# A change to a kernel

A Trainium2 kernel in raw Bass. Each change is traced through the code before it is run; then its result is given, and at the end why.

## The inputs

From the reference program:

~~~python
D_MODEL = 1024
BATCH = 1
SEQ = 512
DEPTH = 2
DEC_BATCH = 1
DEC_SEQ = 256
PAST_LEN = 128
GRID_W = 64
EPS = 1e-6
GLA_HEADS = 4
GLA_KEY_DIM = D_MODEL // 2
GLA_VALUE_DIM = D_MODEL
GLA_DK = GLA_KEY_DIM // GLA_HEADS
GLA_DV = GLA_VALUE_DIM // GLA_HEADS
GATE_RANK = 16
GATE_NORMALIZER = 16.0
GLA_CHUNK = 64
ATT_HEAD_DIM = 64
ATT_Q_HEADS = D_MODEL // ATT_HEAD_DIM
ATT_KV_HEADS = 4
ATT_GROUP = ATT_Q_HEADS // ATT_KV_HEADS
ATT_Q_DIM = ATT_Q_HEADS * ATT_HEAD_DIM
ATT_KV_DIM = ATT_KV_HEADS * ATT_HEAD_DIM
ROPE_AXIS_DIM = ATT_HEAD_DIM // 2
ROPE_THETA = 10000.0
Q_BLOCK = 128
IN_SIZES = (GLA_KEY_DIM, GLA_KEY_DIM, GLA_VALUE_DIM, GATE_RANK, GATE_RANK, GLA_VALUE_DIM,
            ATT_Q_DIM, ATT_KV_DIM, ATT_KV_DIM, ATT_Q_DIM, D_MODEL, D_MODEL)
IN_DIM = sum(IN_SIZES)
kernel_name = 'hybrid_gla_axial_gqa_encoder'
_drawn_inputs = setup_inputs
def setup_inputs(seed: int = 0) -> dict:
    key = jax.random.key(seed)
    ks = jax.random.split(key, 16)
    f32 = jnp.float32
    nrm = lambda k, shape, s: jax.random.normal(k, shape, f32) * s
    return {
        'x_prompt': nrm(ks[0], (BATCH, SEQ, D_MODEL), 1.0),
        'x_sample': nrm(ks[1], (DEC_BATCH, DEC_SEQ, D_MODEL), 1.0),
        'norm_g': 1.0 + nrm(ks[2], (DEPTH, D_MODEL), 0.02),
        'w_in': nrm(ks[3], (DEPTH, D_MODEL, IN_DIM), D_MODEL ** -0.5),
        'w_gate_f': nrm(ks[4], (DEPTH, GATE_RANK, GLA_KEY_DIM), GATE_RANK ** -0.5),
        'b_gate_f': nrm(ks[5], (DEPTH, GLA_KEY_DIM), 0.1),
        'w_gate_b': nrm(ks[6], (DEPTH, GATE_RANK, GLA_KEY_DIM), GATE_RANK ** -0.5),
        'b_gate_b': nrm(ks[7], (DEPTH, GLA_KEY_DIM), 0.1),
        'gla_norm_g': 1.0 + nrm(ks[8], (DEPTH, GLA_DV), 0.02),
        'q_norm_g': 1.0 + nrm(ks[9], (DEPTH, ATT_HEAD_DIM), 0.02),
        'k_norm_g': 1.0 + nrm(ks[10], (DEPTH, ATT_HEAD_DIM), 0.02),
        'w_branch_a': nrm(ks[11], (DEPTH, GLA_VALUE_DIM, D_MODEL), GLA_VALUE_DIM ** -0.5),
        'w_branch_b': nrm(ks[12], (DEPTH, ATT_Q_DIM, D_MODEL), ATT_Q_DIM ** -0.5),
        'w_out': nrm(ks[13], (DEPTH, D_MODEL, D_MODEL), D_MODEL ** -0.5),
        'final_norm_g': 1.0 + nrm(ks[14], (D_MODEL,), 0.02),
    }
def setup_inputs(seed=0):
    import zlib
    import numpy as np
    out = dict(_drawn_inputs(seed))
    spreads = {}
    factors = {'norm_g': 2.878,
     'b_gate_f': 3.768,
     'b_gate_b': 4.066,
     'gla_norm_g': 6.425,
     'q_norm_g': 8.0,
     'k_norm_g': 8.0,
     'final_norm_g': 2.877}
    for name, (base, spread) in spreads.items():
        noise = np.random.default_rng([zlib.crc32(name.encode()), seed]).standard_normal(out[name].shape)
        drawn = base * np.exp(spread * noise) if base else spread * noise
        out[name] = __import__('jax').numpy.asarray(drawn.astype(out[name].dtype))
    for name, factor in factors.items():
        out[name] = (out[name] * factor).astype(out[name].dtype)
    return out
~~~

## The kernel

This version passes the check below. Parts that the changes do not touch are left out, as marked.

~~~python
from contextlib import contextmanager
import numpy as np
import concourse.bass as bass
from concourse import mybir
F32 = mybir.dt.float32
F32R = mybir.dt.float32r
U8 = mybir.dt.uint8
ALU = mybir.AluOpType
ACT = mybir.ActivationFunctionType
AX = mybir.AxisListType
P = 128
D = 1024
KT = D // P
SEQS = (512, 256)
TOK = sum(SEQS)
NT = TOK // P
NTP = SEQS[0] // P
NH = NT // 2
DEPTH = 2
EPS = 1e-6
HALF = 512
FH = TOK // 2
# ... lines 23 to 36 left out
C_QKV, C_GATES, C_ZA, C_QB, C_ZB, C_MA, C_MB = 0, 2048, 2080, 3104, 4640, 5664, 6688
RING = 4
SKEW = 3
# ... lines 40 to 48 stand in the diff
        n = last - at_step
        done += [first + -(-(tiles - first) * (i + 1) // n) for i in range(n)]
        at_step, first = last, tiles
# ... lines 52 to 74 stand in the diff
R_W = R_ACT + 2 * KT * TOK * 4
R_V = R_W + 3 * RING * HALF * 4
R_M = R_V + NT * D * 4
R_O = R_M + NT * D * 4
R_G = R_O + 2 * KT * TOK * 4
R_S = R_G + NT * HALF * 4
ROW = TOK * 4
PER_TURN = {
# ... lines 83 to 94 left out
    "tensor gla v": {
        "w_lo_done": 8, "drained": 6},
# ... lines 97 to 131 left out
class Counts:
# ... lines 133 to 138 left out
    def skip(self, name, by):
        self.base.setdefault(name, self.start.get(name, 0))
        self.n[name] = self.n.get(name, 0) + by
    def peek(self, name, more):
        self.skip(name, 0)
        return self.base[name] + (self.n[name] + more)
    @contextmanager
    def repeat(self, times, loop):
        per = PER_TURN.get(f"{self.who} {loop}", {})
        with self.eng.Fori(0, times) as i:
            for name in per:
                self.skip(name, 0)
            base, n = dict(self.base), dict(self.n)
            for name, by in per.items():
                self.base[name] = base[name] + n[name] + i * by
                self.n[name] = 0
            yield i
            found = {}
            for name in self.n:
                by = self.n[name] - (0 if name in per else n.get(name, 0))
                if by:
                    found[name] = by
            if found != per:
                WRONG[f"{self.who} {loop}"] = found
        for name in self.n:
            self.base[name] = base.get(name, self.start.get(name, 0))
            self.n[name] = n.get(name, 0) + times * found.get(name, 0)
class Semaphores:
    def __init__(self, nc):
        sem = nc.alloc_semaphore
# ... lines 169 to 172 left out
        self.passed = sem("passed")
        self.w_hi_done = sem("w_hi_done")
        self.w_lo_done = sem("w_lo_done")
        self.w_used = sem("w_used")
        self.gemm_ready = sem("gemm_ready")
        self.drained = sem("drained")
        self.bg_free = sem("bg_free")
        self.bg_done = sem("bg_done")
        self.stored = sem("stored")
        self.sil_ready = sem("sil_ready")
        self.sil_used = sem("sil_used")
        self.va_normed = sem("va_normed")
# ... lines 185 to 222 left out
        self.o_read = sem("o_read")
# ... lines 224 to 253 left out
def trunk(nc, x_prompt, x_sample, norm_g, w_in, w_gate_f, b_gate_f, w_gate_b, b_gate_b, gla_norm_g,
          q_norm_g, k_norm_g, w_branch_a, w_branch_b, w_out, final_norm_g,
          identity, masks, rope_cos, rope_sin, y_prompt, y_sample):
    def sb(name, shape, offset, dtype=F32):
        return nc.alloc_sbuf_tensor_at(name, shape, dtype, offset=offset)
    def view(t, start, *dims):
        row = 1
        for n in t.shape[1:]:
            row *= n
        return bass.AP(t, start, [[row, P]] + [list(d) for d in dims])
# ... lines 264 to 271 left out
    act_hi = sb("act_hi", [P, KT, TOK], R_ACT, F32R)
    act_lo = sb("act_lo", [P, KT, TOK], R_ACT + KT * ROW, F32R)
    w_raw = sb("w_raw", [P, RING, HALF], R_W)
    w_hi = sb("w_hi", [P, RING, HALF], R_W + RING * HALF * 4, F32R)
    w_lo = sb("w_lo", [P, RING, HALF], R_W + 2 * RING * HALF * 4, F32R)
    va = sb("va", [P, NT, D], R_V)
    qk_t = sb("qk_t", [P, GH, 2, TOK], R_M)
    q = sb("q", [P, NT, D], R_M)
    ma = sb("ma", [P, NT, D], R_ACT)
# ... lines 281 to 288 stand in the diff
                for i, at in enumerate((R_ACT + KT * ROW, R_ACT))]
    g_row = sb("g_row", [P, D], R_G)
    hn = sb("hn", [P, NH, D], R_V)
# ... lines 292 to 333 left out
    ps = nc.alloc_psum_tensor("ps", [P, 8 * HALF], F32)
    def bank(b, n=HALF):
        return ps[:, b * HALF:b * HALF + n]
# ... lines 337 to 351 left out
    def phase_end(eng, at, own, free=False):
# ... lines 353 to 366 left out
    with nc.Block() as block:
        @block.sync
        def _(sp):
# ... lines 370 to 377 left out
            def load_group(w, layer, col, width=HALF, blocks=KT):
                ld = w.shape[2]
                for k in range(blocks):
                    sp.wait_ge(s.w_lo_done, at("w_lo_done"))
                    src = bass.AP(w.tensor, layer * (D * ld) + col + k * P * ld, [[ld, P], [1, width]])
                    sp.dma_start(w_raw[:, k % RING, 0:width], src).then_inc(s.w_slot[k % RING], 16)
            def load_output(layer):
                for _ in range(2):
                    for i in range(2 * KT):
                        sp.wait_ge(s.w_lo_done, at("w_lo_done"))
                        src = bass.AP(w_out.tensor, layer * (D * D) + i % 2 * HALF + i // 2 * P * D, [[D, P], [1, HALF]])
                        sp.dma_start(w_raw[:, i % RING, :], src).then_inc(s.w_slot[i % RING], 16)
            for layer in range(DEPTH):
                load_group(w_in, layer, C_QKV)
                if layer == 0:
# ... lines 393 to 408 stand in the diff
                load_output(layer)
            for t in range(NT):
                dst, i = tile_of(y_prompt, y_sample, t)
# ... lines 412 to 415 left out
        def _(pe):
            at = Counts("tensor", pe, w_lo_done=RING, drained=8, pt_lo_ready=2, o_drained=1)
            mm = nc.tensor.matmul
            def three_passes(out, s_hi, s_lo, m_hi, m_lo, first, last):
                mm(out, s_hi, m_hi, start=first, stop=False)
                mm(out, s_hi, m_lo, start=False, stop=False)
                return mm(out, s_lo, m_hi, start=False, stop=last)
            def gemm_tokens(a_hi, a_lo, turns=None, first=0, half_free=True):
                for k in range(KT):
                    pe.wait_ge(s.w_lo_done, at("w_lo_done"))
                    if k == KT // 2 and not half_free:
                        pe.wait_ge(s.turn_free, at.peek("turn_free", 2))
                    for t in range(NT):
                        if k == 0:
                            pe.wait_ge(s.drained, at.peek("drained", t + 1 - NT))
                        tok = slice(t * P, (t + 1) * P)
                        last = three_passes(bank(t), a_hi(k)[:, tok], a_lo(k)[:, tok], w_hi[:, k % RING, :],
                                            w_lo[:, k % RING, :], k == 0, k == KT - 1)
                        if k == KT - 1:
                            last.then_inc(s.gemm_ready, 1)
                        if turns and first <= k < first + 3 and t in (2, NT - 1) and (k, t) != (KT - 1, NT - 1):
# ... lines 437 to 460 stand in the diff
                    pe.wait_ge(s.gate_w, at("gate_w"))
                tok = slice(half * FH, (half + 1) * FH)
                for k in range(KT):
                    mm(bank(b, FH), gw[:, k, :], act_hi[:, k, tok], start=(k == 0), stop=False)
                    last = mm(bank(b, FH), gw[:, k, :], act_lo[:, k, tok], start=False, stop=(k == KT - 1))
                last.then_inc(s.gemm_ready, 1)
                at.skip("drained", 1)
            def gemm_features_half(half, banks, behind, turns):
                tok = slice(half * FH, (half + 1) * FH)
                for k in range(KT):
                    pe.wait_ge(s.w_lo_done, at("w_lo_done"))
                    for c in range(4):
                        if k == 0:
                            pe.wait_ge(s.drained, at.peek("drained", c + 1 - behind))
# ... lines 475 to 479 left out
                    (last if k < KT - 1 else pe.drain()).then_inc(s.w_used, 1)
                    turns(k)
                at.skip("drained", 4)
            def gemm_output(first, banks, free, turns):
                for i in range(2 * KT):
                    k, c = divmod(i, 2)
                    pe.wait_ge(s.w_lo_done, at("w_lo_done"))
                    if first == 0 and k == KT // 2 and c == 0:
                        pe.wait_ge(s.turn_free, at.peek("turn_free", 2))
                    for n in range(NH):
# ... lines 490 to 492 left out
                        tok = slice((first + n) * P, (first + n + 1) * P)
# ... lines 494 to 504 left out
            def gemm_features():
                for k in range(KT):
                    pe.wait_ge(s.w_lo_done, at("w_lo_done"))
                    for b in range(8):
# ... lines 509 to 511 left out
                        tok = slice(b % 2 * FH, (b % 2 + 1) * FH)
# ... lines 513 to 576 left out
            def attention_group():
# ... lines 578 to 601 left out
                def turn_p(n):
                    pe.wait_ge(s.exp_done, at("exp_done"))
                    pe.wait_ge(s.pt_lo_ready, at.peek("pt_lo_ready", -1))
# ... lines 605 to 611 left out
                def values(n):
# ... lines 613 to 615 left out
                    pe.wait_ge(s.pt_lo_ready, at.peek("pt_lo_ready", 0))
                    pe.wait_ge(s.o_summed, at("o_summed"))
                    pe.wait_ge(s.o_drained, at.peek("o_drained", 0))
                    nk, key, hi, lo = (4, 0, pt_hi, pt_lo) if u < NTP else (2, NTP, ps_hi, ps_lo)
                    for j in range(nk):
                        both = view(v_hl, (key + j) * 3 * DH + h % 2 * DH, (1, 2 * DH))
                        mm(ps[:, 3 * HALF:3 * HALF + 2 * P], both, hi[:, j, :], start=(j == 0), stop=False)
                        last = mm(ps[:, 3 * HALF:3 * HALF + 2 * P], both, lo[:, j, :], start=False, stop=(j == nk - 1))
                    last.then_inc(s.pv_done, 1)
                def turn_out(tiles, b):
# ... lines 626 to 649 stand in the diff
                    if n + 2 < total and n % UNITS != 1:
                        scores(n + 2)
                    if n % UNITS in (1, 2) and h < GROUP:
                        pe.wait_ge(s.pt_lo_ready, at.peek("pt_lo_ready", 0))
# ... lines 654 to 669 left out
            pe.sem_inc(s.w_used, RING)
# ... lines 671 to 674 left out
            for layer in range(DEPTH):
# ... lines 676 to 687 left out
                pe.wait_ge(s.drained, at.peek("drained", 0))
# ... lines 689 to 691 left out
                pe.sem_inc(s.passed, 1)
                with at.repeat(GH - 1, "gla head") as h:
                    gla_levels(h, GLA_DONE, True)
                    pe.wait_ge(s.gate_used, at("gate_used", 2))
                    gla_values(h)
# ... lines 697 to 708 stand in the diff
                pe.wait_ge(s.o_drained, at.peek("o_drained", 0))
                pe.wait_ge(s.bg_free, at.peek("bg_free", 3))
                o_parts = (lambda k: o_hi[:, k, :]), (lambda k: o_lo[:, k, :])
                b_parts = [lambda k, part=part: b_turned[k // (KT // 2)][part][:, k % (KT // 2), :] for part in range(2)]
                for t in range(NT):
                    half_of(va, 0)(t)
                pe.wait_ge(s.turn_free, at.peek("turn_free", 2))
# ... lines 716 to 718 left out
                pe.wait_ge(s.turn_free, at.peek("turn_free", 2))
                gemm_tokens(*b_parts, half_of(q, 1), half_free=False)
                gemm_tokens(*b_parts, merged_step(0), first=1)
                pe.wait_ge(s.turn_free, at.peek("turn_free", 2))
# ... lines 723 to 732 left out
        def _(act):
            at = Counts("scalar", act, drained=8, bg_free=3)
            act.sem_inc(s.bg_free, 3)
            act.sem_inc(s.o_read, 2)
            act.sem_inc(s.stored, 16)
            A = nc.scalar.activation
            def split(k, width=HALF):
                slot = (k + SKEW) % RING
                act.wait_ge(s.w_slot[slot], at(f"w_slot{slot}", 16))
                act.wait_ge(s.w_used, at("w_used"))
                A(w_hi[:, slot, 0:width], w_raw[:, slot, 0:width], ACT.Copy).then_inc(s.w_hi_done, 1)
            def gate_weights():
                act.wait_ge(s.gate_w_in, at("gate_w_in", 16))
                A(view(gw, 0, (P, KT), (GR, 3), (1, GR)), view(gw_raw, 0, (GR, KT), (0, 3), (1, GR)), ACT.Copy).then_inc(s.gate_w_hi, 1)
            def load_norm(g, start, layer):
                act.dma_start(g_row[:], rows_of(g, start, D)).then_inc(s.g_in, 16)
                if layer < DEPTH:
# ... lines 750 to 774 stand in the diff
                act.wait_ge(s.stat_v, at("stat_v"))
                A(of[:, 2, first:first + n], of[:, 1, first:first + n], ACT.Sqrt).then_inc(s.stat_root, 1)
            def sum_squares(t):
                for half in range(2):
                    last = A(hn[:, t % NH, half * HALF:(half + 1) * HALF], x[:, t, half * HALF:(half + 1) * HALF], ACT.Square,
# ... lines 780 to 782 left out
            def turn_hi(dst, m, t, k0=0, base=6):
                act.wait_ge(s.turned, at("turned"))
                A(dst[:, k0:k0 + 4, t * P:(t + 1) * P],
                  ps[:, (base + m % 2) * HALF:(base + 1 + m % 2) * HALF].rearrange("p (a b) -> p a b", a=4), ACT.Copy).then_inc(s.turn_hi, 1)
            def skip_banks(n):
                at.skip("gemm_ready", n)
                at.skip("drained", n)
# ... lines 790 to 810 left out
            def copy_k(h):
                A(view(scaled, 2 * TOK, (TOK, 3), (1, TOK)), view(qk_t, h * (2 * TOK) + TOK, (0, 3), (1, TOK)), ACT.Copy).then_inc(s.k_ready, 1)
            def merge_k(n):
# ... lines 814 to 816 left out
                A(scaled[:, 4, 0:width], view(scaled, 2 * TOK, (2 * span, width // (2 * span)), (TOK + span, 2), (1, span)), ACT.Copy).then_inc(s.k_ready, 1)
            def fetch_qk(n):
# ... lines 819 to 823 left out
                if n == 1:
                    act.wait_ge(s.totals, at.peek("totals", 1))
# ... lines 826 to 832 left out
                if 2 <= n < 7:
                    c = n - 2
                    src = view(q, c * BGW, (D, NT), (1, BGW)) if c < 4 else view(kv, 0, (HALF, NT), (1, BGW))
                    act.wait_ge(s.sq_used, at("sq_used"))
                    A(view_ps(2 * HALF, (BGW, NT), (1, BGW)), src, ACT.Square).then_inc(s.sq_ready, 1)
# ... lines 838 to 844 stand in the diff
                        act.wait_ge(s.totals, at.peek("totals", 1))
                        gate_magnitudes()
                    if more and n == GATE_STEP + 2:
# ... lines 848 to 854 stand in the diff
                        gate_decays()
                    if not more and n < 8:
                        fetch_qk(n)
                at.skip("totals", NMASK)
                if not more:
                    rsqrt_seed(NSTAT, st_qk)
                act.wait_ge(s.prod, at("prod", GLA_STEPS))
            def gla_out(h):
                act.wait_ge(s.gla_o, at("gla_o"))
                A(view(va, h * GV, (D, NT), (1, GV)), view_ps(2 * HALF, (GV, NT), (1, GV)), ACT.Copy, scale=GK ** -0.5).then_inc(s.act_chain, 1)
# ... lines 865 to 871 left out
                act.drain().then_inc(s.o_read, 1)
            def attention_group(g):
# ... lines 874 to 881 left out
                def copy_pt(n):
                    act.wait_ge(s.pr_turned, at("pr_turned"))
                    if n >= 2 and n % UNITS in (0, 2):
                        act.wait_ge(s.pv_done, at.peek("pv_done", pairs_before(n) - (n % UNITS == 0)))
                    elif n > UNITS and n % UNITS == 4:
                        act.wait_ge(s.pv_done, at.peek("pv_done", pairs_before(n - UNITS) + 1))
                    A(p_turned(n, False), bank(pt_bank(n)), ACT.Copy).then_inc(s.pt_hi_ready, 1)
                def copy_low(n):
                    h = n // UNITS
                    act.wait_ge(s.pv_done, at.peek("pv_done", pairs_before(n) + 1))
                    act.wait_ge(s.o_summed, at("o_summed"))
                    to, of = (slice(0, DH), slice(DH, P)) if h % 2 == 0 else (slice(DH, P), slice(0, DH))
                    A(o_low[to, :], ps[of, 3 * HALF:3 * HALF + 2 * P], ACT.Copy).then_inc(s.o_low_ready, 1)
                splits_done = 0
                def splits_at(n):
# ... lines 897 to 903 stand in the diff
                        act.wait_ge(s.stored, at("stored", 16))
                    if b < 2:
                        act.wait_ge(s.bg_done, at("bg_done"))
                    else:
                        act.wait_ge(s.w_used, at.peek("w_used", (half + 1) * KT + 1 - splits_done))
# ... lines 909 to 915 stand in the diff
                exp_scores(0)
                splits_at(-1)
# ... lines 918 to 944 left out
            for layer in range(DEPTH):
                if layer > 0:
                    skip_banks(2 * NH)
                    for t in range(NH):
                        act.wait_ge(s.drained, at.peek("drained", t + 1 - NH))
# ... lines 950 to 962 left out
                for d, b_gate in enumerate((b_gate_f, b_gate_b)):
                    for h in range(GH):
                        param(bg[:, d, h:h + 1], bass.AP(b_gate.tensor, layer * (GH * GK) + h * GK, [[1, P], [1, 1]]))
                with at.repeat(4, "gla projections"):
                    splits()
# ... lines 968 to 1008 stand in the diff
                for t in range(NT):
                    turn_hi(o_hi, t, t)
                    if t < 4:
                        fetch(zb, J_ZB + t, t * BGW, D, 1, s.zb_in)
                for k in range(KT):
# ... lines 1014 to 1021 left out
                    if 2 <= k < 6:
                        some = view(zb, (k - 2) // 2 * HALF + k % 2 * (NT // 2) * D, (D, NT // 2), (1, HALF))
                        A(some, some, ACT.Silu).then_inc(s.zb_ready, 1)
# ... lines 1025 to 1030 left out
                    if k >= 6:
                        some = view(ma, k % 2 * (NT // 2) * D, (D, NT // 2), (1, HALF))
                        A(some, some, ACT.Sigmoid).then_inc(s.sig_ready, 1)
# ... lines 1034 to 1096 left out
        def _(pool):
            at = Counts("gpsimd", pool)
            G = nc.gpsimd
            def split(k, width=HALF):
                slot = (k + SKEW) % RING
                pool.wait_ge(s.w_hi_done, at("w_hi_done"))
                G.tensor_tensor(w_lo[:, slot, 0:width], w_raw[:, slot, 0:width],
                                                  w_hi[:, slot, 0:width].bitcast(F32), ALU.subtract).then_inc(s.w_lo_done, 1)
# ... lines 1105 to 1113 left out
            def gla_fix(h):
# ... lines 1115 to 1117 left out
                pool.sem_inc(s.passed, 1)
# ... lines 1119 to 1122 left out
            def gla_levels(h, start, more):
                for n in range(GLA_STEPS):
                    if more and n == 1:
                        pool.wait_ge(s.gate_exp, at("gate_exp"))
# ... lines 1127 to 1133 stand in the diff
                src, row = (q, t * D + part * HALF) if part < 2 else (kv, t * HALF)
                if n == 0:
                    pool.wait_ge(s.tables, at("tables"))
                    pool.wait_ge(s.qkv_in, at("qkv_in", 6 * 16))
                pool.wait_ge(s.rot2_free, at("rot2_free"))
                for half in range(2):
                    last = G.tensor_tensor(
# ... lines 1141 to 1145 left out
            def attention_group(g):
                pool.wait_ge(s.group_free, at("group_free"))
                pool.sem_inc(s.passed, 1)
                def stage_q(h):
# ... lines 1150 to 1154 left out
                    pool.sem_inc(s.passed, 1)
                    G.tensor_tensor(q_st[:, :, 1, :], q_src,
                                    q_st[:, :, 0, :].bitcast(F32), ALU.subtract).then_inc(s.q_staged, 1)
                def split_values():
                    pool.wait_ge(s.group_free, at("group_free"))
                    pool.sem_inc(s.passed, 1)
# ... lines 1161 to 1164 left out
                    pool.sem_inc(s.passed, 1)
# ... lines 1166 to 1169 left out
                for i in range(BG_BLOCKS):
                    if i == 1:
                        split_values()
# ... lines 1173 to 1179 stand in the diff
            G.memset(wg[:], 0.0).then_inc(s.wg_clear, 1)
            gate_weights()
            for k in range(SKEW):
                split(k - SKEW)
            for layer in range(DEPTH):
                splits()
                with at.repeat(4, "gla projections"):
                    splits()
                pool.wait_ge(s.param, at("param", (8 + 2 * GH) * 16))
                pool.sem_inc(s.passed, 1)
# ... lines 1190 to 1206 stand in the diff
                    attention_group(g)
                with at.repeat(4, "groups"):
                    splits()
                ahead = layer + 1 < DEPTH
# ... lines 1211 to 1220 left out
        def _(dve):
# ... lines 1222 to 1272 left out
            def rank_gates(half):
                dve.wait_ge(s.gemm_ready, at("gemm_ready"))
                tok = slice(half * FH, (half + 1) * FH)
# ... lines 1276 to 1370 left out
            def merge(g, add):
                m = mb if add else ma
                dve.wait_ge(s.sig_ready, at("sig_ready", 2))
                for t in range(NT):
# ... lines 1375 to 1377 left out
                    if add:
                        V.tensor_tensor(sig, bank(t), sig, ALU.mult).then_inc(s.drained, 1)
                        dve.wait_ge(s.drained, at("drained"))
                        V.tensor_tensor(out, out, sig, ALU.add).then_inc(s.merged_ready, 1)
                    else:
                        V.tensor_tensor(out, bank(t), sig, ALU.mult).then_inc(s.drained, 1)
                        at.skip("drained", 1)
# ... lines 1385 to 1395 left out
            def square_sums(c):
                dve.wait_ge(s.sq_ready, at("sq_ready"))
                out = view(st_qk, c * GROUP, (AH, NT), (1, GROUP)) if c < KVH else view(st_qk, NT * AH, (KVH, NT), (1, KVH))
                V.tensor_reduce(out, view_ps(2 * HALF, (BGW, NT), (DH, GROUP), (1, DH)), AX.X, ALU.add).then_inc(s.sq_used, 1)
            def value_norms(c):
                for t in range(NT):
# ... lines 1402 to 1411 stand in the diff
                heads = 8 if part < 2 else KVH
                src, row = (q, t * D + part * HALF) if part < 2 else (kv, t * HALF)
                stat = t * AH + part * 8 if part < 2 else NT * AH + t * KVH
# ... lines 1415 to 1424 left out
            def attention_group(g):
                def stack_q(h, first, b):
                    dve.wait_ge(s.q_turned, at("q_turned"))
                    start, n = (0, 4 * P) if first else (4 * P, 2 * P)
                    V.tensor_copy(q_hl[:, h % 2, start:start + n], bank(b, n)).then_inc(s.q_stack, 1)
# ... lines 1430 to 1433 left out
                for part, dst in enumerate((k_hh, k_ll)):
                    dve.wait_ge(s.k_turned, at("k_turned"))
                    V.tensor_copy(dst[:], ps[:, 0:TOK]).then_inc(s.k_stack, 1)
# ... lines 1437 to 1448 left out
                def sum_parts(n):
                    h, u = divmod(n, UNITS)
                    rows = slice(0, DH) if h % 2 == 0 else slice(DH, P)
                    tok = PAIR_END.index(u) * 2 * P
# ... lines 1453 to 1498 left out
            for layer in range(DEPTH):
# ... lines 1500 to 1504 left out
                for b in range(8):
                    dve.wait_ge(s.gemm_ready, at("gemm_ready"))
                    V.tensor_copy(view(qk_t, TOK + b // 2 * 2 * TOK + b % 2 * FH, (1, FH)), bank(b, FH)).then_inc(s.drained, 1)
                    at.skip("drained", 1)
                with at.repeat(2, "gla v") as g:
                    drain_banks(lambda t: V.tensor_copy(view(va, t * D + g * HALF, (1, HALF)), bank(t)))
# ... lines 1511 to 1523 left out
                rsqrt_begin(NT * GH, GV, settled=True)
                for n in range(3 * NT):
                    rope(n)
# ... lines 1527 to 1541 stand in the diff
                turn_lo(o_hi, o_lo, tiles)
                turn_lo(o_hi, o_lo, tiles, 4)
                for g in range(2):
                    for some in range(2):
# ... lines 1546 to 1548 left out
                        last = V.tensor_tensor(out, out, view(zb, start, (D, NT // 2), (1, HALF)), ALU.mult)
# ... lines 1550 to 1567 left out
def shape_constants():
    tok = np.arange(P)
# ... lines 1570 to 1596 left out
~~~

## The check

Each version is built for the chip and then run in the instruction-level simulator with its race detector on. The run must end, and the outputs must be finite and agree with the reference within bounds. A version can fail by a data race, a semaphore race, a deadlock, NaN or inf, wrong values, a read of memory that it has not written, or a refusal by the build. The simulator fills memory that was never written with NaN and refuses most reads of bytes that still belong to an earlier tile. The race detector takes semaphore waits and drains, with what follows from them, as order. Queue order serves between TensorE's matmuls and transposes, except in the row-tile case below; on another engine it does not order a compute instruction's write after an earlier compute instruction's read, whatever the distance. It also counts as data races, when nothing orders them, two engines on one PSUM bank and 32-partition quadrant, reads included; two matmuls from different row tiles of one tiling mode into one bank and quadrant; and two Pool instructions in which different Q7 cores both read or both write the same 16 partitions, the cores being counted from each operand's start partition. A wait on an engine's compute instruction covers its earlier compute instructions. Most reads of SBUF or PSUM bytes last written under another tensor's name are refused, padding included.

## Change 1, to the kernel above

~~~diff
--- before.py
+++ after.py
@@ -40,9 +40,15 @@
 BGW = 256
 BG_BANK = 5
 J_Q, J_K, J_V, J_ZB, J_MA, J_MB, NBG = 0, 4, 5, 6, 10, 14, 18
+P_GATE, P_MERGE = 4, 5
 BG_BLOCKS = 2 * KT
-BG_TILES = BG_BLOCKS * NT
-ROPE_GROUPS = 5
+BG_TILES = BG_BLOCKS * NH
+BG_HALF = KT * NH
+GATE_BANKS = (5, 6, 7, 0, 1, 2), (3, 4, 5, 6, 7, 0), 1
+ROPE_BLOCKS = 3 * KT
+def rope_block(n):
+    at = n * 5 * KT // (3 * NT)
+    return at // 2 if at < 4 * KT else at - 2 * KT
 def spread(first, steps, *parts):
     done, at_step = [], 0
     for last, tiles in parts:
@@ -52,23 +58,23 @@
     assert len(done) == steps
     return done
 def start_steps(block, first, done, blocks):
-    return {i: -1 if i * NT < first else next((n for n, d in enumerate(done) if i * NT < d), len(done))
+    return {i: -1 if i * NH < first else next((n for n, d in enumerate(done) if i * NH < d), len(done))
             for i in range(block, block + blocks)}
-GLA_FIRST, ATT_FIRST = KT * NT, 20
+GLA_FIRST, ATT_FIRST = BG_HALF, 10
 GLA_STEPS = len(LEVELS) + 1
 GLA_GROUPS = 2 * GH + 1
 GLA_TURN = GLA_FIRST + BG_TILES
-GLA_DONE = spread(GLA_FIRST, GLA_STEPS, (1, GLA_FIRST + 4), (5, GLA_FIRST + KT * NT), (9, GLA_TURN - 6), (GLA_STEPS, GLA_TURN))
+GLA_DONE = spread(GLA_FIRST, GLA_STEPS, (1, GLA_FIRST + 2), (5, GLA_FIRST + BG_HALF), (9, GLA_TURN - NH), (GLA_STEPS, GLA_TURN))
 GATE_STEP = 3
-ATT_TAIL = 12
-ATT_TILES = (3, 3, 3, 3, 2, 2, 3, 3, 4, 2, 3, 4, 4, 4, 3, 4, 4, 3, 4, 3)
+ATT_TAIL = 6
+ATT_TILES = (1, 2, 1, 2, 1, 1, 2, 1, 2, 1, 1, 2, 2, 2, 2, 1, 2, 2, 2, 2)
 ATT_DONE = [ATT_FIRST + sum(ATT_TILES[:n + 1]) for n in range(GROUP * UNITS)]
-assert ATT_DONE[-1] == BG_TILES - ATT_TAIL and KT * NT in ATT_DONE
+assert ATT_DONE[-1] == BG_TILES - ATT_TAIL and BG_HALF in ATT_DONE
 ATT_PIECE = 9
-assert [ATT_DONE[ATT_PIECE + i] for i in (-1, 0)] == [KT * NT - 2, KT * NT]
+assert [ATT_DONE[ATT_PIECE + i] for i in (-1, 0)] == [BG_HALF - 1, BG_HALF]
 PAIR_END = (1, 3, 4)
 ATT_START = start_steps(0, ATT_FIRST, ATT_DONE, BG_BLOCKS)
-GLA_START = start_steps(GLA_FIRST // NT, GLA_FIRST, GLA_DONE, BG_BLOCKS)
+GLA_START = start_steps(GLA_FIRST // NH, GLA_FIRST, GLA_DONE, BG_BLOCKS)
 BASE = 16512
 R_X = BASE
 R_ACT = R_X + NT * D * 4
@@ -281,8 +287,8 @@
     zb = sb("zb", [P, NT, D], R_ACT + NT * D * 4)
     mb = sb("mb", [P, NT, D], R_M)
     merged = sb("merged", [P, NT, D], R_V)
-    stg = sb("stg", [P, NT, BGW], R_G)
-    proj = nc.dram_tensor("proj", [P, NBG, NT, BGW], F32, kind="Internal")
+    stg = sb("stg", [P, NH, HALF], R_G)
+    proj = nc.dram_tensor("proj", [P, NT, NBG * BGW], F32, kind="Internal")
     o_hi = sb("o_hi", [P, KT, TOK], R_O, F32R)
     o_lo = sb("o_lo", [P, KT, TOK], R_O + KT * ROW, F32R)
     b_turned = [(sb(f"b_hi{i}", [P, KT // 2, TOK], at, F32R), sb(f"b_lo{i}", [P, KT // 2, TOK], at + KT // 2 * ROW, F32R))
@@ -393,16 +399,16 @@
                     sp.dma_start(mask_raw[:], masks).then_inc(s.masks_in, 16)
                 with at.repeat(4, "gla projections") as g:
                     load_group(w_in, layer, g * HALF + C_QKV)
-                load_group(w_in, layer, C_QB, BGW)
+                load_group(w_in, layer, C_QB)
                 with at.repeat(GH, "gla background") as h:
                     for i in range(2):
-                        load_group(w_in, layer, h * (2 * BGW) + C_QB + BGW + i * BGW, BGW)
-                load_group(w_in, layer, C_ZB + 3 * BGW, BGW)
-                with at.repeat(4, "rope background") as i:
-                    load_group(w_in, layer, i * BGW + C_ZA, BGW)
+                        load_group(w_in, layer, h * HALF + C_QB + i * HALF)
+                with at.repeat(2, "rope background") as i:
+                    load_group(w_in, layer, i * HALF + C_ZA)
+                load_group(w_in, layer, C_QB + P_GATE * HALF)
                 with at.repeat(KVH, "attention background") as g:
                     for i in range(2):
-                        load_group(w_in, layer, g * (2 * BGW) + C_MA + i * BGW, BGW)
+                        load_group(w_in, layer, g * HALF + C_QB + P_MERGE * HALF)
                 for w, name in ((w_branch_a, "gla branch"), (w_branch_b, "attention branch")):
                     with at.repeat(2, name) as g:
                         load_group(w, layer, g * HALF)
@@ -437,24 +443,45 @@
                             turns(2 * (k - first) + t // 3)
                     (last if k < KT - 1 else pe.drain()).then_inc(s.w_used, 1)
                 at.skip("drained", NT)
-            def background(start, stop, bank0=BG_BANK, spare=0, ends=False):
+            def background(start, stop, bank0=BG_BANK, back=NH, ends=False):
                 for u in range(start, stop):
-                    i, t = divmod(u, NT)
+                    i, n = divmod(u, NH)
                     k = i % KT
-                    if t == 0:
+                    if n == 0:
                         pe.wait_ge(s.w_lo_done, at("w_lo_done"))
-                    if k == 0 and t % 2 == 0:
-                        pe.wait_ge(s.bg_free, at.peek("bg_free", 1 - 3 * spare))
+                    if k == 0:
+                        pe.wait_ge(s.bg_free, at.peek("bg_free", NH + 1 - back))
                         at.skip("bg_free", 1)
-                    out = ps[:, bank0 * HALF + t * BGW:bank0 * HALF + (t + 1) * BGW]
-                    tok = slice(t * P, (t + 1) * P)
-                    mm(out, act_hi[:, k, tok], w_hi[:, k % RING, 0:BGW], start=(k == 0 and t % 2 == 0), stop=False, skip_group_check=True)
-                    mm(out, act_hi[:, k, tok], w_lo[:, k % RING, 0:BGW], start=False, stop=False, skip_group_check=True)
-                    last = mm(out, act_lo[:, k, tok], w_hi[:, k % RING, 0:BGW], start=False, stop=(k == KT - 1), skip_group_check=True)
-                    if t == NT - 1:
+                    t = i // KT % 2 * NH + n
+                    last = three_passes(bank(bank0 + n), act_hi[:, k, t * P:(t + 1) * P], act_lo[:, k, t * P:(t + 1) * P],
+                                        w_hi[:, k % RING, :], w_lo[:, k % RING, :], k == 0, k == KT - 1)
+                    if n == NH - 1:
                         last.then_inc(s.w_used, 1)
-                    elif ends and k == KT - 1 and t % 2 == 1:
+                    elif ends and k == KT - 1:
                         last.then_inc(s.bg_done, 1)
+            def gate_columns(banks, behind):
+                def tile(k, t):
+                    if k == 0:
+                        if t == behind:
+                            pe.wait_ge(s.o_read, at.peek("o_read", 2))
+                            pe.sem_inc(s.passed, 1)
+                        pe.wait_ge(s.bg_free, at.peek("bg_free", NH + 1 - (NH if behind and t < NH else 8)))
+                        at.skip("bg_free", 1)
+                    last = three_passes(bank(banks[t]), act_hi[:, k, t * P:(t + 1) * P], act_lo[:, k, t * P:(t + 1) * P],
+                                        w_hi[:, k % RING, :], w_lo[:, k % RING, :], k == 0, k == KT - 1)
+                    if k == KT - 1 and t < NT - 1:
+                        last.then_inc(s.bg_done, 1)
+                    return last
+                for k in range(KT):
+                    pe.wait_ge(s.w_lo_done, at("w_lo_done"))
+                    late = behind is not None and k < 2
+                    for t in range(NT - late):
+                        last = tile(k, t)
+                    if not late:
+                        last.then_inc(s.w_used, 1)
+                    elif k == 1:
+                        for early in range(2):
+                            tile(early, NT - 1).then_inc(s.w_used, 1)
             def gemm_gates(half, b):
                 pe.wait_ge(s.turn_free, at.peek("turn_free", 2))
                 if half == 0:
@@ -626,24 +653,24 @@
                     pe.wait_ge(s.o_summed, at.peek("o_summed", 1))
                     turn_stack(lambda t: view(o_t, t * P, (1, P)), b * HALF, tiles).then_inc(s.o_turned, 1)
                     at.skip("o_drained", 1)
-                background(0, 12)
+                background(0, 6)
                 for part in range(2):
                     pe.wait_ge(s.k_staged, at("k_staged"))
                     if part == 1:
                         pe.wait_ge(s.k_stack, at("k_stack"))
                     turn_stack(lambda t: view(k_st, part * TOK + t * P, (1, P)).bitcast(F32), 0, range(NT)).then_inc(s.k_turned, 1)
-                    background(12 + part * 2, 14 + part * 2)
+                    background(6 + part, 7 + part)
                     if part == 0:
                         pe.wait_ge(s.o_drained, at.peek("o_drained", 0))
                         q_turn_first(4)
                 pe.wait_ge(s.q_stack, at("q_stack"))
                 q_turn_second(4)
-                background(16, 18)
+                background(8, 9)
                 pe.wait_ge(s.k_stack, at("k_stack"))
                 total = GROUP * UNITS
                 for n in range(2):
                     scores(n)
-                background(18, ATT_FIRST)
+                background(9, ATT_FIRST)
                 for n in range(total):
                     h = n // UNITS + 1
                     turn_p(n)
@@ -697,12 +724,9 @@
                 gla_levels(GH - 1, GLA_DONE, False)
                 gla_values(GH - 1)
                 phase_end(pe, at, s.pe_phase, free=True)
-                background(0, KT * NT)
-                pe.wait_ge(s.o_read, at.peek("o_read", 2))
-                pe.sem_inc(s.passed, 1)
-                with at.repeat(ROPE_GROUPS // 2, "rope background"):
-                    background(0, KT * NT, BG_BANK - 3, spare=1)
-                    background(0, KT * NT, spare=1)
+                gate_columns(GATE_BANKS[0], NT - 1)
+                gate_columns(GATE_BANKS[1], None)
+                background(BG_HALF, 2 * BG_HALF, GATE_BANKS[2], 8)
                 phase_end(pe, at, s.pe_phase, free=True)
                 with at.repeat(KVH, "attention group"):
                     attention_group()
@@ -750,25 +774,25 @@
                     ld = w_in.shape[2]
                     act.dma_start(gw_raw[:], bass.AP(w_in.tensor, layer * (D * ld) + C_GATES, [[ld, P], [P * ld, KT], [1, GR]])).then_inc(s.gate_w_in, 16)
             def copy_sum(func, bank0, b):
-                A(stg[:, 2 * b:2 * b + 2, :].rearrange("p a b -> p (a b)"), bank(bank0 + b), func).then_inc(s.bg_free, 1)
+                A(stg[:, b, :], bank(bank0 + b), func).then_inc(s.bg_free, 1)
             def copy_sums(func, bank0):
                 for b in range(3):
                     copy_sum(func, bank0, b)
                 act.wait_ge(s.bg_free, at("bg_free", 3))
-            def store(j, bank0=BG_BANK):
+            def store(pair, half, bank0=BG_BANK):
                 act.wait_ge(s.w_used, at.peek("w_used", 1))
                 act.wait_ge(s.stored, at("stored", 16))
                 copy_sums(ACT.Copy, bank0)
-                store_sums(j)
-            def store_sums(j):
-                act.dma_start(bass.AP(proj, j * (NT * BGW), [[NBG * NT * BGW, P], [1, NT * BGW]]),
-                              stg[:].rearrange("p a b -> p (a b)")).then_inc(s.stored, 16)
+                store_sums(pair, half)
+            def store_sums(pair, half):
+                act.dma_start(bass.AP(proj, pair * HALF + half * NH * NBG * BGW, [[NT * NBG * BGW, P], [NBG * BGW, NH], [1, HALF]]),
+                              stg[:]).then_inc(s.stored, 16)
             def all_stored():
                 act.wait_ge(s.stored, at.peek("stored", 16))
             def fetch(dst, j, start, row, n, sem):
                 for c in range(n):
                     act.dma_start(view(dst, start + c * BGW, (row, NT), (1, BGW)),
-                                  bass.AP(proj, (j + c) * (NT * BGW), [[NBG * NT * BGW, P], [BGW, NT], [1, BGW]])).then_inc(sem, 16)
+                                  bass.AP(proj, (j + c) * BGW, [[NT * NBG * BGW, P], [NBG * BGW, NT], [1, BGW]])).then_inc(sem, 16)
             def param(dst, src):
                 act.dma_start(dst, src).then_inc(s.param, 16)
             def rsqrt_seed(n, of=st, first=0):
@@ -838,7 +862,7 @@
             def gla_levels(h, start, more):
                 for n in range(GLA_STEPS):
                     if n == 5:
-                        store(2 * h + 1)
+                        store(h, 1)
                     if 1 <= n < len(LEVELS):
                         merge_k(n)
                     if more and n == GATE_STEP + 1:
@@ -848,7 +872,7 @@
                         gate_exps()
                     for i in start:
                         if start[i] == n:
-                            split(i, BGW)
+                            split(i)
                     if more and n == GATE_STEP + 3:
                         gate_logs()
                     if more and n == GATE_STEP + 6:
@@ -897,7 +921,7 @@
                     nonlocal splits_done
                     for i in range(BG_BLOCKS):
                         if (-2 if i < 3 else ATT_START[i]) == n:
-                            split(i, BGW if i + SKEW < BG_BLOCKS else HALF)
+                            split(i)
                             splits_done += 1
                 def piece(half, b):
                     if b == 0:
@@ -909,7 +933,7 @@
                     copy_sum(ACT.Copy, BG_BANK, b)
                     if b == 2:
                         act.wait_ge(s.bg_free, at("bg_free", 3))
-                        store_sums(g * 2 + J_MA + half)
+                        store_sums(g + P_MERGE, half)
                 A(k_st[:, 0, :, :, :], view(kv, g * DH, (HALF, NT), (0, 2), (1, DH)), ACT.Copy).then_inc(s.k_staged, 1)
                 splits_at(-2)
                 total = GROUP * UNITS
@@ -968,41 +992,45 @@
                 skip_banks(2 * (1 + 4) + 8 + 2 * NT)
                 phase_end(act, at, s.act_phase)
                 gate_magnitudes()
-                split(0, BGW)
+                split(0)
                 gate_exps()
                 gate_logs()
-                split(1, BGW)
+                split(1)
                 copy_k(0)
                 gate_decays()
-                for i in range(2, GLA_FIRST // NT):
-                    split(i, BGW)
-                store(0)
+                for i in range(2, KT):
+                    split(i)
+                store(0, 0)
                 with at.repeat(GH - 1, "gla head") as h:
                     gla_levels(h, GLA_START, True)
                     copy_k(h + 1)
-                    store(2 * h + 2)
+                    store(h + 1, 0)
                     gla_out(h)
                 gla_levels(GH - 1, GLA_START, False)
-                store(GLA_GROUPS - 1)
+                store(P_GATE, 0)
                 gla_out(GH - 1)
                 phase_end(act, at, s.act_phase)
                 param(gv_row[:], rows_of(gla_norm_g, layer * GV, GV))
-                for i in range(ROPE_GROUPS * KT):
-                    split(i % KT, BGW)
+                for i in range(ROPE_BLOCKS):
+                    split(i % KT)
                     if i == 0:
                         rsqrt_seed(NT * GH)
-                    if i % KT == KT - 1:
-                        if i < KT:
-                            store(J_ZB + 3, BG_BANK - i // KT % 2 * 3)
-                        else:
-                            act.wait_ge(s.w_used, at.peek("w_used", 1))
-                            if i < 2 * KT:
+                    if i in (KT - 1, 2 * KT - 1):
+                        for half in range(2):
+                            if i == KT - 1 and half == 0:
                                 all_stored()
                             else:
                                 act.wait_ge(s.sil_used, at("sil_used"))
-                            copy_sums(ACT.Silu, BG_BANK - i // KT % 2 * 3)
+                            for n in range(NH):
+                                if half * NH + n < NT - 1:
+                                    act.wait_ge(s.bg_done, at("bg_done"))
+                                else:
+                                    act.wait_ge(s.w_used, at.peek("w_used", 1))
+                                A(stg[:, n, :], bank(GATE_BANKS[i // KT][half * NH + n]), ACT.Silu).then_inc(s.bg_free, 1)
+                            act.wait_ge(s.bg_free, at("bg_free", NH))
                             act.sem_inc(s.sil_ready, 1)
-                at.skip("sil_used", 1)
+                act.wait_ge(s.sil_used, at("sil_used"))
+                store(P_GATE, 1, GATE_BANKS[2])
                 phase_end(act, at, s.act_phase)
                 with at.repeat(KVH, "attention group") as g:
                     attention_group(g)
@@ -1127,7 +1155,7 @@
                         gla_fix(h + 1)
                     for i in start:
                         if start[i] == n:
-                            split(i, BGW)
+                            split(i)
             def rope_swapped(n):
                 t, part = n // 3, n % 3
                 heads = 8 if part < 2 else KVH
@@ -1173,7 +1201,7 @@
                     if h < GROUP and (i == 2 if h == 1 else ATT_START[i] > 2 + UNITS * (h - 2)):
                         stage_q(h)
                         h += 1
-                    split(i, BGW if i + SKEW < BG_BLOCKS else HALF)
+                    split(i)
                 assert h == GROUP
                 at.skip("q_turned", 2)
             pool.sem_inc(s.w_lo_done, RING)
@@ -1190,17 +1218,17 @@
                 at.skip("param", 5 * 16)
                 gla_fix(0)
                 phase_ends()
-                for i in range(GLA_FIRST // NT):
-                    split(i, BGW)
+                for i in range(KT):
+                    split(i)
                 with at.repeat(GH - 1, "gla head") as h:
                     gla_levels(h, GLA_START, True)
                 gla_levels(GH - 1, GLA_START, False)
                 at.skip("gate_exp", 1)
                 phase_ends()
-                for i in range(ROPE_GROUPS * KT):
-                    split(i % KT, BGW)
+                for i in range(ROPE_BLOCKS):
+                    split(i % KT)
                     for n in range(3 * NT):
-                        if n * ROPE_GROUPS * KT // (3 * NT) == i:
+                        if rope_block(n) == i:
                             rope_swapped(n)
                 phase_ends()
                 with at.repeat(KVH, "attention group") as g:
@@ -1402,10 +1430,12 @@
                     out = view(va, t * D + c * GV, (1, GV))
                     last = V.scalar_tensor_tensor(out, out, st[:, 4, t * GH + c:t * GH + c + 1], gv_row[:], ALU.mult, ALU.mult)
                 last.then_inc(s.va_normed, 1)
-            def gate_columns(c):
+            def gate_values(i):
+                pair, half = divmod(i, 2)
                 dve.wait_ge(s.sil_ready, at("sil_ready"))
-                dve.wait_ge(s.va_normed, at("va_normed"))
-                out = view(va, c * BGW, (D, NT), (1, BGW))
+                if half == 0:
+                    dve.wait_ge(s.va_normed, at("va_normed", 2))
+                out = view(va, half * NH * D + pair * HALF, (D, NH), (1, HALF))
                 V.tensor_tensor(out, out, stg[:], ALU.mult).then_inc(s.sil_used, 1)
             def rope(n):
                 t, part = n // 3, n % 3
@@ -1527,15 +1557,12 @@
                     if n == 1:
                         rsqrt_end(NT * GH, st, st[:, 4, 0:NT * GH])
                         dve.wait_ge(s.param, at("param", 16))
-                    if n in (3, 7, 11):
-                        value_norms(n // 4)
-                    if n in (6, 10, 14):
-                        gate_columns(n // 4 - 1)
-                value_norms(3)
+                    if n in (2, 4, 10, 12):
+                        value_norms((2, 4, 10, 12).index(n))
+                    if n in (8, 9, 15, 16):
+                        gate_values((8, 9, 15, 16).index(n))
                 dve.sem_inc(s.passed, 1)
                 phase_end(dve, at, s.dve_phase)
-                gate_columns(3)
-                dve.sem_inc(s.passed, 1)
                 with at.repeat(KVH, "attention group") as g:
                     attention_group(g)
                 tiles = [(t, t) for t in range(NT)]
~~~

### Trace

1. Hunks in order.
 - Constants: `BG_TILES` = 16·3 = 48, `BG_HALF` = 24, `GATE_BANKS`, `ROPE_BLOCKS` = 24, new `rope_block`, rescaled `GLA_DONE` and `ATT_TILES`.
 - `stg` becomes `[P, NH, HALF]`, and `proj` becomes token-major.
 - sync: 512-wide loads, with each column pair loaded once per token half.
 - tensor: `background` with one tile per bank, new `gate_columns`, attention prefix 0..10 tiles, and a rope phase on banks 5,6,7,0,1,2 / 3,4,5,6,7,0 / 1,2,3.
 - scalar: `store(pair, half)`, `fetch`, full-width splits, and a 24-block rope loop with `bg_done`, `sil_used`, `sil_ready`.
 - gpsimd: full-width splits, and `rope_swapped` placed by `rope_block`.
 - vector: `gate_values` replaces `gate_columns`, called at n = 8, 9, 15, 16, with `value_norms` at 2, 4, 10, 12.

2. Constants. `ATT_TILES` sums to 14 over its first ten entries and 18 over the last ten. `ATT_DONE[-1]` = 10 + 32 = 42 = 48 − 6. `ATT_DONE[8]` = 23 and `ATT_DONE[9]` = 24, so both asserts hold.

3. `stg` holds 3·512 = 1536 elements, as 6·256 did, so its bytes are unchanged. `proj` has 18·256 = 4608 columns per token tile. Pair p covers blocks 2p and 2p+1: pair 2 is J_K and J_V, pairs 3 and 4 are zb, 5 and 6 ma, 7 and 8 mb. `store_sums` writes at `pair * HALF + half * NH * NBG * BGW`, and `fetch` reads at `(j + c) * BGW` with the same row step 4608. The layouts agree.

4. Are loads and blocks in one order? GLA prefix: pair 0, half 0. Head h loads pairs h and h+1. `background` takes `i // KT % 2`: blocks 8..15 give half 1 and 16..23 give half 0, matching `store(h, 1)` at n = 5 and `store(h + 1, 0)` after. The last head ends on pair 4 half 0, which is `store(P_GATE, 0)`. The rope phase loads two za groups and then pair 4, which PE consumes with `background(BG_HALF, 2 * BG_HALF, ...)`, half 1. Attention loads each of pairs 5..8 twice. The order is consistent.

5. PSUM reuse in the rope phase. Scalar starts `bg_free` at 3. With `back=NH`, use u waits for u + 1, so u − 3 must be freed. With 8 it waits for u − 4, so u − 8 must be freed. The bank sequence 5,6,7,0,1,2,3,4,5,6,7,0,1,2,3 is cyclic mod 8, so u − 8 is the right owner. The first three uses have `back=NH`, covering the GLA background. Banks 2..4 held `gla_out`'s input; tile t = 5 waits for `o_read` before bank 2, and banks 3 and 4 come later. Whether banks 0 and 1 are released by `phase_end(pe, at, s.pe_phase, free=True)` lies in lines left out; nothing printed shows a pending reader.

6. Late tiles. For k = 0 and 1 the first column does t = 0..4; then `tile(0, 5)` and `tile(1, 5)` run, each incrementing `w_used`. Each bank gets its start matmul at k = 0 before the rest. The PSUM page of the Trainium skill says that a first matmul's clear covers its own 2 KiB bank, and here one bank carries one group, so no partial sum is lost.
 The ring has four slots and block 1 is already split, so this delay does not block.

7. Scalar counts. Column one: t = 0..4 wait on `bg_done` (PE increments for `t < NT - 1`, five), and t = 5 waits on `w_used` plus 1. After `split(7)` that names block 7, incremented by tile (7, 5). `bg_free` grows 12 in the two columns and 3 in `store`, against 15 PE uses. `sil_used` is waited at (7, half 1), (15, half 0), (15, half 1) and after the loop: four, against four `gate_values`. The totals match; the placement remains to be checked.

8. Placement on scalar. The program is `split(0)` ... `split(7)`, then at i = 7: half 0 waits `all_stored`, reads banks 5,6,7 and increments `sil_ready`. Half 1 then executes `act.wait_ge(s.sil_used, at("sil_used"))`, before `split(8)` in the same queue. Which vector instruction meets this wait?

9. `sil_used` number 1 comes from `gate_values(0)`, called under `if n in (8, 9, 15, 16)`. On vector `rope(n)` stands first in the loop body, so rope(0) to rope(8) precede it.

10. What does rope(8) need? gpsimd issues `rope_swapped(n)` after `split(i % KT)` where `rope_block(n) == i`.
 - n = 0: 0. n = 1: 40//18 = 2, so block 1.
 - n = 7: 280//18 = 15, so block 7.
 - n = 8: 320//18 = 17, so block 8.
 - n = 14: 560//18 = 31, so block 15. n = 15: 600//18 = 33 ≥ 32, so 33 − 16 = 17.
 - n = 17: 680//18 = 37, so block 21.
 Hence `rope_swapped(8)` follows `split(8)` on gpsimd, which begins with `pool.wait_ge(s.w_hi_done, ...)`; that increment is scalar's `A(w_hi[...]).then_inc(s.w_hi_done, 1)` of its own split(8).

11. The loop: scalar at i = 7, half 1, waits for gate_values(0); gate_values(0) is behind rope(8) on vector; rope(8) needs the swapped product of index 8 from gpsimd; gpsimd is behind split(8); split(8) needs scalar's split(8), which is behind the wait. No other printed instruction increments `sil_used`.

12. Could rope(8) run without `rope_swapped(8)`? The body after the `stat` line is left out, so its wait is not printed. Both functions use the same `t, part = n // 3, n % 3` and the same source rows, and gpsimd waits on `rot2_free` per index. The vector loop covers exactly 18 indices with no tail call after it, so rope(17) has to use product 17 inside its own call; a lag of one index has no place to be flushed. The dependency of rope(8) on product 8 is therefore the only reading that fits.

13. Did the earlier placement have the same shape? Old scalar first waited for `sil_used` at i = 23, for gate_columns(0) at n = 6, whose product was at block 240//18 = 13. That was already issued. Its later waits, i = 31 for n = 10 (block 22) and i = 39 for n = 14 (block 31), were also behind. The new first wait needs block 8 while scalar stands at block 7. The second column repeats it: at i = 15 half 0 needs n = 9, block 10, which is fine, but half 1 needs n = 15, block 17.

14. Remaining places. `value_norms` at 2, 4, 10, 12 gives two before gate_values(0) and two more before gate_values(2), agreeing with `va_normed` plus 2 for even halves. Its columns `half * NH * D + pair * HALF` match `stg`. The multiply is a legal SBUF-only vector operation. The attention pieces keep two `bg_done` and three `bg_free` per half.

15. Weighing. Banks, layouts and counts close on printed lines. The cycle of steps 8 to 11 is set by program order on three queues and holds on every schedule, with one unseen wait inferred. Earlier instructions offer no printed race or bad value. The forecast is that the run stops in layer 0's rope phase, with scalar waiting on `sil_used`, gpsimd on `w_hi_done` and vector on the ninth swapped product.

Verdict before the run: it deadlocks (chance of passing: 8 in 100).

### Result

The version deadlocked.

~~~text
DeadlockException: Deadlock detected!
simulate(): machine quiescent with 54 timeline(s) still parked — deadlock:
  core 0 I-12097: parked on SemWait { wait: SyncWait { sync_type: semaphore, id: 105, ant_name: Some("w_hi_done"), wait_mode: sem_ge_imm, wait_value: Some(124), wait_reg: None }, receive_overhead_ns: 35 }
  core 0 I-13594: parked on SemWait { wait: SyncWait { sync_type: semaphore, id: 169, ant_name: Some("rot2_ready"), wait_mode: sem_ge_imm, wait_value: Some(9), wait_reg: None }, receive_overhead_ns: 7 }
[cut]
~~~

## Trying a fix

Steps 10, 11 and 13 found it. `w_hi_done` 124 is 3 + 40 + 72 + 9, gpsimd's split(8); `rot2_ready` 9 is vector's rope(8). The message is cut before scalar. `gate_values(0)` and `gate_values(2)` must precede products needing blocks 8 and 16.

~~~diff
--- before.py
+++ after.py
@@ -1560,6 +1560,6 @@
                     if n in (2, 4, 10, 12):
                         value_norms((2, 4, 10, 12).index(n))
-                    if n in (8, 9, 15, 16):
-                        gate_values((8, 9, 15, 16).index(n))
+                    if n in (7, 9, 14, 16):
+                        gate_values((7, 9, 14, 16).index(n))
                 dve.sem_inc(s.passed, 1)
                 phase_end(dve, at, s.dve_phase)
~~~

Products 7 and 14 follow splits 7 and 15, which scalar issues before the two waits, so both cycles open. The other two calls, at 9 and 16, need blocks 10 and 19, and scalar reaches them. Each even half still follows its two `value_norms`, and no count changes. The risk is a second fault in the attention groups or in left-out waits, which the deadlock hid; the matching counts there make a pass the likelier end. Chance of passing: 82 in 100.

The patched version passed the check.

The pass confirms that moving two vector calls opens both waits; the patched version was not run on a chip. It cures the fault, adds no wait and gives up no part of the change. The moves to 7 and to 14 were not tested apart. For "products needing blocks 8 and 16", the second is wrong: product 15 needs block 17. The 40 in the sum guesses at the left-out `splits()` as eight blocks.

## Why change 1 failed

The deciding rule comes from the code: in a ring of queues, each stands at an unmet wait whose increment lies behind the next queue's wait. Before the change, scalar's first `sil_used` wait stood at i = 23 and its product at block 13, so the increment needed no later split. A chip would hang too, since the Trainium skill's hang page lists an unsatisfiable set of semaphore waits as a cause.

The trace in hindsight. The forecast was right, and steps 8 to 11 decided it. One clause of step 1 is too wide: the two za groups are loaded once for both token halves, not once per half. It does not touch the forecast.

Step 12 inferred the unprinted wait of `rope`; the message confirms it. Step 5 left the release of banks 0 and 1 to unseen lines; the patched version leaves those banks as they were and passes, which speaks for the simulator only.

Step 13's second cycle, `sil_used` at i = 15 needing block 17, lay beyond the point where the failing run stopped. It is absent from the patched version, where the call stands at n = 14, block 15.

To carry over. When a change moves a wait in one engine's queue, compute which step of the other engines releases it. Check that this step needs, directly or through further queues, no increment that the waiting engine issues after the wait; here that increment was a split's.
